# A change to a kernel

A Trainium2 kernel in Tile. Each change is traced through the code before it is run; then its result is given, and at the end why.

## The inputs

From the reference program:

~~~python
D_MODEL = 1024
BATCH = 1
SEQ = 512
DEPTH = 1
CONV_CH = 512
CONV_GROUPS = 8
CONV_K = 3
N_HEADS = 8
N_KV_GROUPS = 2
HEADS_PER_GROUP = N_HEADS // N_KV_GROUPS
HEAD_DIM = 64
ATTN_WIDTH = N_HEADS * HEAD_DIM
KV_WIDTH = N_KV_GROUPS * HEAD_DIM
MIX_WIDTH = CONV_CH + ATTN_WIDTH
ROPE_THETA = 500000.0
ROT_DIM = HEAD_DIM // 4
CMP_BLOCK = 32
CMP_STRIDE = 16
CMP_HIDDEN = 256
SLC_BLOCK = 64
SLC_TOP_N = 16
WINDOW = 512
Q_BLOCK = 128
D_FF = 2816
MACARON_W = 0.5
N_MOD = 9
IN_WIDTH = 3 * CONV_CH + ATTN_WIDTH + 6 * KV_WIDTH + 3 * N_HEADS
EPS = 1e-6
NEG = -1e30
BIG = 1e9
kernel_name = "hymba_conv_nsa_macaron_adaln"
_drawn_inputs = setup_inputs
def setup_inputs(seed: int = 0) -> dict:
    key = jax.random.key(seed)
    ks = jax.random.split(key, 32)
    f32 = jnp.float32
    def nrm(k, shape, s):
        return jax.random.normal(k, shape, f32) * s
    def gain(k, shape):
        return 1.0 + 0.02 * jax.random.normal(k, shape, f32)
    L, D = DEPTH, D_MODEL
    return {
        "x": nrm(ks[0], (BATCH, SEQ, D), 1.0),
        "c": nrm(ks[1], (BATCH, D), 1.0),
        "positions": jnp.tile(jnp.arange(SEQ, dtype=jnp.int32)[None, :], (BATCH, 1)),
        "w_ada": nrm(ks[2], (L, D, N_MOD * D), 0.5 * D ** -0.5),
        "b_ada": nrm(ks[3], (L, N_MOD * D), 0.1),
        "g_ffn1": gain(ks[4], (L, D)),
        "w1_gate": nrm(ks[5], (L, D, D_FF), D ** -0.5),
        "w1_up": nrm(ks[6], (L, D, D_FF), D ** -0.5),
        "w1_down": nrm(ks[7], (L, D_FF, D), D_FF ** -0.5),
        "g_mix": gain(ks[8], (L, D)),
        "w_in": nrm(ks[9], (L, D, IN_WIDTH), D ** -0.5),
        "conv_w": nrm(ks[10], (L, CONV_K, CONV_CH), CONV_K ** -0.5),
        "cmp_pos_k": nrm(ks[11], (L, CMP_BLOCK, HEAD_DIM), 0.5),
        "cmp_pos_v": nrm(ks[12], (L, CMP_BLOCK, HEAD_DIM), 0.5),
        "w_cmpk1": nrm(ks[13], (L, CMP_BLOCK * HEAD_DIM, CMP_HIDDEN), (CMP_BLOCK * HEAD_DIM) ** -0.5),
        "w_cmpk2": nrm(ks[14], (L, CMP_HIDDEN, HEAD_DIM), CMP_HIDDEN ** -0.5),
        "w_cmpv1": nrm(ks[15], (L, CMP_BLOCK * HEAD_DIM, CMP_HIDDEN), (CMP_BLOCK * HEAD_DIM) ** -0.5),
        "w_cmpv2": nrm(ks[16], (L, CMP_HIDDEN, HEAD_DIM), CMP_HIDDEN ** -0.5),
        "g_out_conv": gain(ks[17], (L, CONV_CH)),
        "g_out_attn": gain(ks[18], (L, ATTN_WIDTH)),
        "w_out": nrm(ks[19], (L, MIX_WIDTH, D), MIX_WIDTH ** -0.5),
        "g_ffn2": gain(ks[20], (L, D)),
        "w2_gate": nrm(ks[21], (L, D, D_FF), D ** -0.5),
        "w2_up": nrm(ks[22], (L, D, D_FF), D ** -0.5),
        "w2_down": nrm(ks[23], (L, D_FF, D), D_FF ** -0.5),
        "g_final": gain(ks[24], (D,)),
    }
def setup_inputs(seed=0):
    import zlib
    import numpy as np
    out = dict(_drawn_inputs(seed))
    spreads = {}
    factors = {'g_ffn1': 8.0,
     'g_mix': 6.878,
     'cmp_pos_k': 4.955,
     'g_out_conv': 64.0,
     'g_out_attn': 64.0,
     'g_ffn2': 23.005,
     'g_final': 8.067,
     'cmp_pos_v': 5.009}
    for name, (base, spread) in spreads.items():
        noise = np.random.default_rng([zlib.crc32(name.encode()), seed]).standard_normal(out[name].shape)
        drawn = base * np.exp(spread * noise) if base else spread * noise
        out[name] = __import__('jax').numpy.asarray(drawn.astype(out[name].dtype))
    for name, factor in factors.items():
        out[name] = (out[name] * factor).astype(out[name].dtype)
    return out
~~~

## The kernel

This version passes the check below. Parts that the changes do not touch are left out, as marked.

~~~python
import heapq
import math
from contextlib import ExitStack
import numpy as np
import concourse.bass as bass
import concourse.tile as tile
from concourse import mybir
from concourse._compat import with_exitstack
F32 = mybir.dt.float32
F32R = mybir.dt.float32r
BF16 = mybir.dt.bfloat16
I32 = mybir.dt.int32
AF = mybir.ActivationFunctionType
OP = mybir.AluOpType
AX = mybir.AxisListType
PSUM = bass.MemoryType.PSUM
P = 128
T = 512
D = 1024
DK = D // P
F = 2816
FK = F // P
FH = FK // 2
NB = T // P
HD = 64
NPAIR = 4
SCALE = HD ** -0.5
EPS = 1e-6
NEG = -1e30
NC_CMP = 31
UNIT = 1024
GRP = 3
DEBUG = False
TAU0, TAU = 9.0, 9.8
MAGIC = 1.5 * 2.0 ** 23
PI2_1 = 6.28125
PI2_2 = round((2 * math.pi - PI2_1) * 2 ** 21) / 2 ** 21
PI2_3 = 2 * math.pi - PI2_1 - PI2_2
_COLS = {}
_at = 0
for _n, _w in (("c", 8), ("b", 72), ("g1", 8), ("gm", 8), ("g2", 8), ("gf", 8), ("gc", 4), ("ga", 4),
               ("cw", 12), ("pk", 32), ("pv", 32), ("w2k", 128), ("w2v", 128)):
    _COLS[_n] = (_at, _w)
    _at += _w
N_COLS = _at
_CON = {}
_at = 0
for _n, _w in (("ident", 128), ("rot", 128), ("mask", 128), ("valid", 128), ("blk", 2), ("one", 1),
               ("freq", 1), ("sgn", 1), ("isrot", 1), ("eps", 1), ("halfpi", 1)):
    _CON[_n] = (_at, _w)
    _at += _w
N_CON = _at
class Flow:
    def __init__(self):
        self.now, self.n, self.q, self.inside = 0.0, 0, [], False
    def at(self, delay, f, *args):
        self.n += 1
        heapq.heappush(self.q, (self.now + delay, self.n, f, args))
    def chain(self, *steps):
        (delay, f), rest = steps[0], steps[1:]
        def go():
            f()
            if rest:
                self.chain(*rest)
        self.at(delay, go)
    def tick(self, cost):
        self.now += cost
        if not self.inside:
            self.run(self.now)
    def run(self, until):
        self.inside = True
        while self.q and self.q[0][0] <= until:
            t, _, f, args = heapq.heappop(self.q)
            self.now = max(self.now, t)
            f(*args)
            until = max(until, self.now) if until < 1e9 else until
        self.inside = False
    def finish(self):
        self.run(1e12)
@with_exitstack
def tile_hymba_layer(ctx: ExitStack, tc: tile.TileContext, xT, pos, cols_d, con_d, wa0, wa1, f1a, f1b, f1d,
                     wia, wib, wiv, wc1, woa, wob, f2a, f2b, f2d, out):
    nc = tc.nc
    pass
    const = ctx.enter_context(tc.tile_pool(name="const", bufs=1))
    wp = ctx.enter_context(tc.tile_pool(name="wp", bufs=4))
    hp = ctx.enter_context(tc.tile_pool(name="hp", bufs=1))
    sp = ctx.enter_context(tc.tile_pool(name="sp", bufs=2))
    ps = ctx.enter_context(tc.tile_pool(name="ps", bufs=1, space=PSUM))
    flow = Flow()
    FULL = slice(0, T)
    HALVES = (slice(0, T // 2), slice(T // 2, T))
    def bank(i, shape=(P, T)):
        return ps.tile(list(shape), F32, name=f"b{i}")
    def mm(o, lhsT, rhs, start, stop):
        n = rhs.free_size()
        nc.tensor.matmul(o, lhsT, rhs, start=start, stop=stop)
        flow.tick(max(n / 2400, 0.085) if lhsT.dtype != F32 else max(n / 600, 0.2))
    def mm3(o, w, x_, start, stop):
        n = x_[0].free_size()
        nc.tensor.matmul(o, w[0], x_[0], start=start, stop=False)
        nc.tensor.matmul(o, w[0], x_[1], start=False, stop=False)
        nc.tensor.matmul(o, w[1], x_[0], start=False, stop=stop)
        flow.tick(3 * max(n / 2400, 0.09))
    def transpose(o, i, ident):
        nc.tensor.transpose(o, i, ident)
        flow.tick(0.109)
    class Weights:
        def __init__(self, units):
            self.units, self.raw, self.tiles = units, {}, {}
            self.loaded = self.made = self.used = self.freed = 0
            self.ahead = 3
        def load(self):
            src, n = self.units[self.loaded][0], self.units[self.loaded][0].shape[-1]
            w = wp.tile([P, UNIT], F32, name="raw")
            nc.sync.dma_start(w[:, :n], src)
            self.raw[self.loaded] = w
            self.loaded += 1
        def make(self):
            src, eng = self.units[self.made]
            n = src.shape[-1]
            w = self.raw.pop(self.made)
            hi = wp.tile([P, UNIT], F32R, name="whi")
            lo = wp.tile([P, UNIT], F32R, name="wlo")
            nc.scalar.activation(hi[:, :n], w[:, :n], AF.Copy)
            eng.tensor_sub(lo[:, :n], w[:, :n], hi[:, :n].bitcast(F32))
            self.tiles[self.made] = (hi, lo)
            self.made += 1
        def pump(self):
            while self.made < min(self.freed + 4, self.used + self.ahead, len(self.units)):
                if self.loaded <= self.made:
                    self.load()
                self.make()
            while self.loaded < min(self.made + 4, len(self.units)):
                self.load()
        def next(self, keep=False):
            if not keep:
                self.freed = self.used
            i = self.used
            self.used += 1
            self.pump()
            return self.tiles[i]
        def free(self, n):
            self.freed += n
            self.pump()
    DV, PO = nc.vector, nc.gpsimd
    def ffn_units(wa, wb, wd, first):
        u = [(wa[d], first) for d in range(DK)]
        u += [(wb[f - GRP, i], DV) for f in range(GRP, FH) for i in range(2)]
        u += [(wd[0, n], DV) for n in range(FH)]
        u += [(wb[f - GRP, i], DV) for f in range(FH, FK) for i in range(2)]
        return u + [(wd[1, n], DV) for n in range(FH)]
    FILL = ["cv", "q2", "ck"] + [f"c{n}" for n in range(5)] + ["q3"] + [f"c{n}" for n in range(5, 12)]
    mix_units = [(wia[d], PO if d > 3 else DV) for d in range(DK)] + [(wiv[u], PO) for u in range(3)]
    for f in FILL:
        if f in ("cv", "ck"):
            mix_units += [(wc1[int(f == "cv"), u], PO) for u in range(4)]
        else:
            mix_units += [(wib[int(f[1:]) - 2 if f[0] == "q" else 2 + int(f[1:])], PO)]
    mix_units += [(woa[k], PO) for k in range(DK)] + [(wob[d], DV) for d in range(3)]
    W = Weights(ffn_units(f1a, f1b, f1d, PO) + mix_units + ffn_units(f2a, f2b, f2d, DV))
    col = const.tile([P, N_COLS], F32, name="col")
    con = const.tile([P, N_CON], F32, name="con")
    nc.sync.dma_start(col, cols_d)
    x = [const.tile([P, T], F32, name=f"x{d}") for d in range(DK)]
    for d in range(DK):
        (nc.scalar if d % 2 else nc.sync).dma_start(x[d], xT[d])
        if d == 0:
            nc.scalar.dma_start(con, con_d)
    def cv(n, i=0, w=1):
        a = _COLS[n][0] + i
        return col[:, a:a + w]
    def kv(n, i=0, w=None):
        a, full = _CON[n]
        return con[:, a + i:a + i + (full if w is None else w)]
    def split(src, hi, lo):
        nc.scalar.activation(hi, src, AF.Copy)
        nc.vector.tensor_sub(lo, src, hi.bitcast(F32))
    def rsqrt(v, y, u):
        n = 3
        guess = float(0x5f3759df - (n << 23) - (1 << 31))
        nc.vector.tensor_scalar(y.bitcast(I32), v.bitcast(I32), -0.5, guess, op0=OP.mult, op1=OP.add)
        for i in range(n):
            s = -0.125 * (-2.0) ** i
            nc.vector.scalar_tensor_tensor(u, y, 1.0 / (s * s), y, op0=OP.mult, op1=OP.mult)
            nc.vector.tensor_mul(u, u, v)
            nc.vector.scalar_tensor_tensor(y, u, 3.0, y, op0=OP.subtract, op1=OP.mult)
    cact = const.tile([P, DK], F32, name="cact")
    nc.scalar.activation(cact, cv("c", 0, 8), AF.Silu)
    mod = const.tile([P, 9, DK], F32, name="mod")
    am = const.tile([P, 3, DK], F32, name="am")
    gb = const.tile([P, DK], F32, name="gb")
    nc.vector.scalar_tensor_tensor(gb, cv("b", 8, 8), 1.0, cv("g1", 0, 8), op0=OP.add, op1=OP.mult)
    g8 = {0: "g1", 1: "gm", 2: "g2"}
    class Norm:
        def __init__(self, banks):
            self.s = sp.tile([P, T], F32, name="ssum", bufs=1)
            self.banks, self.rb, self.first = banks, {}, set()
        def add(self, d, ts):
            q = sp.tile([P, T], F32, name="sq")
            new = ts.start not in self.first
            self.first.add(ts.start)
            if ts == FULL:
                self.first |= {h.start for h in HALVES}
            o = self.s if new else q
            nc.scalar.activation(o[:, ts], x[d][:, ts], AF.Square)
            if not new:
                nc.vector.tensor_add(self.s[:, ts], self.s[:, ts], q[:, ts])
        def stats(self, i, ts):
            nb = (ts.stop - ts.start) // P
            self.b = bank(self.banks[i])
            v = sp.tile([P, 3, NB], F32, name="rstd")
            for t in range(nb):
                mm(self.b[:, t:t + 1], self.s[:, ts.start + t * P:ts.start + (t + 1) * P], kv("one"), True, True)
            nc.vector.tensor_scalar(v[:, 0, :nb], self.b[:, :nb], 1.0 / D, EPS, op0=OP.mult, op1=OP.add)
            rsqrt(v[:, 0, :nb], v[:, 1, :nb], v[:, 2, :nb])
            self.r = v
        def rows(self, i, ts):
            nb = (ts.stop - ts.start) // P
            for t in range(nb):
                transpose(self.b[:, t * P:(t + 1) * P], self.r[:, 1, t:t + 1].to_broadcast([P, P]), kv("ident"))
            self.rb[i] = self.b[:, :nb * P]
    hhi, hlo = {}, {}
    def build_h(s, d, ts, rb, between=lambda: None):
        if ts.start == 0:
            hhi[d] = hp.tile([P, T], F32R, name=f"hhi{d}")
            hlo[d] = hp.tile([P, T], F32R, name=f"hlo{d}")
        t = sp.tile([P, T], F32, name="tmp", bufs=3)[:, :ts.stop - ts.start]
        nc.vector.scalar_tensor_tensor(t, x[d][:, ts], am[:, s, d:d + 1], rb, op0=OP.mult, op1=OP.mult)
        sh = mod[:, 3 * s, d:d + 1]
        nc.scalar.activation(hhi[d][:, ts], t, AF.Identity, bias=sh)
        between()
        nc.vector.scalar_tensor_tensor(hlo[d][:, ts], t, sh, hhi[d][:, ts].bitcast(F32), op0=OP.add, op1=OP.subtract)
    def cols(w, j, n=P):
        return w[0][:, j * n:(j + 1) * n], w[1][:, j * n:(j + 1) * n]
    def h_of(d, ts=FULL):
        return hhi[d][:, ts], hlo[d][:, ts]
    def residual(d, a, gate, ts=FULL):
        nc.vector.scalar_tensor_tensor(x[d][:, ts], a[:, ts], gate, x[d][:, ts], op0=OP.mult, op1=OP.add)
    def in_halves(parts, norm):
        for i, ts in enumerate(HALVES):
            for d, f in parts:
                f(ts)
                norm.add(d, ts)
            flow.chain((1.7, lambda i=i, ts=ts: norm.stats(i, ts)), (3.2, lambda i=i, ts=ts: norm.rows(i, ts)))
    def first_group(s, norm):
        order = [(0, 0), (0, 1), (0, 2), (0, 3), (1, 0), (1, 1), (0, 4), (1, 2), (0, 5), (1, 3), (0, 6), (1, 4),
                 (0, 7), (1, 5), (1, 6), (1, 7)]
        accs, ws, built = {}, {}, 0
        for n, (i, d) in enumerate(order):
            while i not in norm.rb:
                assert flow.q
                flow.run(flow.q[0][0])
            while built < min(len(order), n + 3) and order[built][0] in norm.rb:
                j, e = order[built]
                build_h(s, e, HALVES[j], norm.rb[j])
                built += 1
            if i == 0:
                ws[d] = W.next(keep=d > 0)
            ts = HALVES[i]
            for j in range(6):
# ... lines 262 to 267 left out
    def project(a):
        w = W.next()
        for d in range(DK):
            mm3(a, cols(w, d), h_of(d), d == 0, d == DK - 1)
        return a
    def ffn(s, gp, accs, aside=lambda f: None):
        ghi, glo = {}, {}
        turn = [0]
        def acc():
            turn[0] += 1
            return bank((turn[0] - 1) % 6)
        def glu(f, pg, pu):
            sg = gp.tile([P, T], F32, name="sg", bufs=2)
            nc.scalar.activation(sg, pg, AF.Silu)
            g = sp.tile([P, T], F32, name="tmp", bufs=3)
            nc.vector.tensor_mul(g, sg, pu)
            ghi[f] = gp.tile([P, T], F32R, name="ghi", bufs=FH)
            glo[f] = gp.tile([P, T], F32R, name="glo", bufs=FH)
            split(g, ghi[f], glo[f])
        gate = [mod[:, 3 * s + 2, d:d + 1] for d in range(DK)]
        tiles = {}
        def part(half, d, a, ts, keep=False):
            for k in range(FH):
                u, j = divmod(d * FH + k, 8)
                if (half, u) not in tiles:
                    tiles[half, u] = W.next(keep)
                f = half * FH + k
                mm3(a[:, ts], cols(tiles[half, u], j), (ghi[f][:, ts], glo[f][:, ts]), k == 0, k == FH - 1)
            residual(d, a, gate[d], ts)
        for f in range(GRP):
            glu(f, accs[2 * f], accs[2 * f + 1])
        for f in range(GRP, FK):
            if f == FH:
                for d in range(DK):
                    part(0, d, acc(), FULL)
            pg = project(bank(6) if f == GRP else acc())
            pu = project(bank(7) if f == GRP else acc())
            glu(f, pg, pu)
            aside(f)
        norm = Norm((6, 7))
        for d in range(DK - 2):
            part(1, d, bank((d + 4) % 6), FULL)
            norm.add(d, FULL)
        a = {d: bank((d + 4) % 6) for d in (DK - 2, DK - 1)}
        in_halves([(d, lambda ts, d=d: part(1, d, a[d], ts, True)) for d in a], norm)
        return norm
    start = ctx.enter_context(ExitStack())
    ap = start.enter_context(tc.tile_pool(name="ap", bufs=2))
    wf = {}
    def load_first(d):
        wf[d] = ap.tile([P, DK, 2 * P], F32, name="wfirst", bufs=DK)
        nc.sync.dma_start(wf[d], wa0[d])
    norm = Norm((6,))
    for d in range(DK):
        load_first(d)
        if d < 4:
            W.load()
    for d in range(DK):
        norm.add(d, FULL)
    accs = {j: bank(j) for j in range(6)}
    a_of = {}
    def ada_first(d):
        w = wf.pop(d)
        a = ap.tile([P, 4, 2 * P], F32, name="afirst")
        a_of[d] = a
        for k in range(2):
            nc.scalar.activation(a[:, 2 + k], w[:, 6 + k], AF.Copy, scale=cact[:, 6 + k:7 + k])
        for k in range(6):
            o, sc = a[:, k % 2], cact[:, k:k + 1]
            if k < 2:
                nc.vector.tensor_scalar(o, w[:, k], sc, None, op0=OP.mult)
            else:
                nc.vector.scalar_tensor_tensor(o, w[:, k], sc, o, op0=OP.mult, op1=OP.add)
            if k % 2:
                yield
    def modulation(d):
        pc = bank(7, (P, 2))
        for i in range(2):
            for k in range(4):
                mm(pc[:, i:i + 1], a_of[d][:, k, i * P:(i + 1) * P], kv("one"), k == 0, k == 3)
        nc.scalar.activation(am[:, 0, d:d + 1], pc[:, 1:2], AF.Identity, scale=cv("g1", d), bias=gb[:, d:d + 1])
        nc.scalar.activation(mod[:, 0, d:d + 1], pc[:, 0:1], AF.Identity, bias=cv("b", d))
    for _ in ada_first(0):
        pass
    norm.stats(0, FULL)
    norm.rows(0, FULL)
    W.ahead = 1
    W.pump()
    modulation(0)
    for _ in ada_first(1):
        pass
    modulation(1)
    for d in range(DK):
        nxt = iter(ada_first(d + 2) if d + 2 < DK else ())
        build_h(0, d, FULL, norm.rb[0], lambda: next(nxt, None))
        for _ in nxt:
            pass
        w = W.next()
        for j in range(6):
            if j == 3 and d + 2 < DK:
                modulation(d + 2)
            mm3(accs[j], cols(w, j), h_of(d), d == 0, d == DK - 1)
    W.ahead = 3
    start.close()
    order = [2, 4, 3, 5, 7, 6, 8]
    ada_acc = [None]
    aq_exit = ExitStack()
    aq = aq_exit.enter_context(tc.tile_pool(name="aq", bufs=2))
    aw = {}
    AHEAD = 4
    def ada_load(n):
        if n < 7 * DK:
            aw[n] = aq.tile([P, D], F32, name="araw", bufs=AHEAD)
            nc.sync.dma_start(aw[n], wa1[n // DK, n % DK])
    def ada_step(n):
        i, k = divmod(n, DK)
        w = aw.pop(n)
        if k == 0:
            ada_acc[0] = aq.tile([P, D], F32, name="adaacc")
            nc.vector.tensor_scalar(ada_acc[0], w, cact[:, 0:1], None, op0=OP.mult)
        else:
            a = ada_acc[0]
            nc.vector.scalar_tensor_tensor(a, w, cact[:, k:k + 1], a, op0=OP.mult, op1=OP.add)
        ada_load(n + AHEAD)
        if k < DK - 1:
            return
        a, m, pc = ada_acc[0], order[i], bank(7, (P, DK))
        def reduce(d):
            mm(pc[:, d:d + 1], a[:, d * P:(d + 1) * P], kv("one"), True, True)
            if d < DK - 1:
                return
            nc.vector.tensor_add(mod[:, m], pc, cv("b", m * 8, 8))
            s, r = divmod(m, 3)
            if r == 1:
                nc.vector.scalar_tensor_tensor(am[:, s], mod[:, m], 1.0, cv(g8[s], 0, 8), op0=OP.add, op1=OP.mult)
            elif r == 2 and s != 1:
                nc.vector.tensor_scalar(mod[:, m], mod[:, m], 0.5, None, op0=OP.mult)
        for d in range(DK):
            flow.at(14.0 + 1.5 * d, reduce, d)
    ctab = const.tile([P, T], F32, name="ctab")
    stab = const.tile([P, T], F32, name="stab")
    def rope_tables():
        pi = aq.tile([P, T], I32, name="posi", bufs=1)
        nc.sync.dma_start(pi, bass.AP(tensor=pos.tensor, offset=pos.offset, ap=[[0, P], [1, T]]))
        yield
        ang, k, kh = ctab, stab, aq.tile([P, T], F32, name="kh", bufs=1)
# ... lines 414 to 432 left out
        nc.scalar.activation(ctab, ang, AF.Sin, scale=-1.0, bias=kv("halfpi"))
# ... lines 434 to 437 left out
    def aside1(f):
        for n in range((f - GRP) * 3, min((f - GRP) * 3 + 3, 7 * DK)):
            ada_step(n)
        if f >= FH - 3:
            next(tables, None)
    for n in range(AHEAD):
        ada_load(n)
    with tc.tile_pool(name="g0", bufs=1) as gp:
        norm = ffn(0, gp, accs, aside1)
    aq_exit.close()
    with ExitStack() as mixer:
        mx = mixer.enter_context(tc.tile_pool(name="mx", bufs=1))
        pa = mixer.enter_context(tc.tile_pool(name="pa", bufs=1))
        early = ExitStack()
        me = early.enter_context(tc.tile_pool(name="me", bufs=1))
        LO_, HI_ = slice(0, HD), slice(HD, P)
        ident = kv("ident")
        accs = first_group(1, norm)
        identb = mx.tile([P, P], BF16, name="identb")
        maskb = mx.tile([P, P], BF16, name="maskb")
        nc.gpsimd.tensor_copy(identb, ident)
        nc.gpsimd.tensor_copy(maskb, kv("mask"))
        Vh = mx.tile([P, NB, 2, 3 * HD], F32R, name="Vh")
        Vl = mx.tile([P, NB, 2, 3 * HD], F32R, name="Vl")
        for v in (Vh, Vl):
            nc.gpsimd.memset(v[:, :, :, HD:2 * HD].bitcast(F32), 0.0)
        G = mx.tile([P, NB, 24], F32, name="G")
        valid = kv("valid").rearrange("p (t n) -> p t n", t=NB)
        vneg = mx.tile([P, NB, 32], F32, name="vneg")
        nc.gpsimd.tensor_scalar(vneg, valid, 1.0, -NEG, op0=OP.subtract, op1=OP.mult)
        vcb = mx.tile([64, P], F32, name="vcb")
        nc.gpsimd.memset(vcb, 0.0)
        kcst = [mx.tile([P, 32], F32R, name=f"kcst{g}") for g in range(2)]
        kclo = [mx.tile([P, 32], F32R, name=f"kclo{g}") for g in range(2)]
# ... lines 472 to 475 left out
        def aux(shape=(P, T)):
            side[0] += 1
            return bank(4 + side[0] % 2, shape)
        def rope_raw(a):
            r = (me if zp is None else zp).tile([P, T], F32, name="raw_r", bufs=5 if zp is None else 1)
            nc.scalar.activation(r, a, AF.Copy)
            return r
        def rotate(r, then, pool=None):
            o = me.tile([P, T], F32, name="kc") if pool else pa.tile([P, T], F32, name="rope", bufs=2)
            nc.gpsimd.tensor_mul(o, r, ctab)
            def go():
                pr = aux()
                mm(pr, kv("rot"), r, True, True)
                t = sp.tile([P, T], F32, name="tmp", bufs=3)
                nc.vector.tensor_mul(t, pr, stab)
                nc.vector.tensor_add(o, o, t)
                then(o)
            return go
        def keys(src, st, lo):
            for g, h in enumerate((LO_, HI_)):
                nc.scalar.activation(st[g][LO_], src[h], AF.Copy)
                nc.scalar.activation(st[g][HI_], src[h], AF.Copy)
                nc.vector.tensor_sub(lo[g][h], src[h], st[g][h].bitcast(F32))
        K, Q = {}, {}
        def key_stack(b):
            def then(o):
                st = [mx.tile([P, T], F32R, name=f"ks{b}{g}") for g in range(2)]
                lo = mx.tile([P, T], F32R, name=f"kl{b}")
                keys(o, st, (lo, lo))
                K[b] = (st, lo)
            return then
        def query_stack(c):
            def then(o):
                Q[c] = []
                for g, (h, other) in enumerate(((LO_, HI_), (HI_, LO_))):
                    q = mx.tile([P, T], F32R, name=f"qs{g}", bufs=3)
                    nc.scalar.activation(q[h], o[h], AF.Copy)
                    nc.vector.tensor_sub(q[other], o[h], q[h].bitcast(F32))
                    Q[c].append(q)
            return then
        def blocks(src, pn, eng):
            b = me.tile([P, 16, 2, 32], F32, name="blk")
# ... lines 518 to 527 left out
            hi = me.tile([P, 16, 64], F32R, name="blkh")
            lo = me.tile([P, 16, 64], F32R, name="blkl")
            split(b.rearrange("p a g n -> p a (g n)"), hi, lo)
            return hi, lo
        def hidden(parts, o, then):
# ... lines 533 to 539 left out
            th = me.tile([64, 256], F32, name="th")
            nc.scalar.activation(th, o, AF.Tanh, scale=0.5)
            nc.vector.tensor_scalar(th, th, 0.5, 0.5, op0=OP.mult, op1=OP.add)
            h = me.tile([64, 256], F32, name="hid")
            nc.vector.tensor_mul(h, o, th)
            hT = me.tile([P, 2, 64], F32, name="hT")
            def turned():
                pt = aux((P, 2, 64))
                for j in range(2):
                    transpose(pt[:, j], h[:, j * P:(j + 1) * P], ident[:64, :64])
                nc.vector.tensor_copy(hT, pt)
# ... lines 551 to 553 left out
        def values_done(hT):
            pv = aux()
            for j in range(2):
                mm(pv[:64, :HD], hT[:, j], w2v[:, j], j == 0, j == 1)
            for g in range(2):
                nc.vector.tensor_copy(vcb[g * 32:(g + 1) * 32, g * HD:(g + 1) * HD], pv[g * 32:(g + 1) * 32, :HD])
        def keys_done(hT):
            pk = aux()
            for g in range(2):
                for j in range(2):
                    mm(pk[g * HD:(g + 1) * HD, :32], w2k[:, j], hT[:, j, g * 32:(g + 1) * 32], j == 0, j == 1)
            keys(pk[:, :32], kcst, kclo)
# ... lines 566 to 571 left out
        def rest_kw():
            rotate(r_kw, key_stack(1))()
            flow.at(2.0, rest_kc)
        def rest_kc():
            def done(o):
                kb["o"] = o
            rotate(r_kc, done, me)()
            flow.at(2.0, lambda: rotate(r_q1, query_stack(1))())
        flow.at(6.5, rest_kw)
        def ends(v, t):
            return bass.AP(tensor=v.tensor, offset=v.offset + t * 6 * HD,
                           ap=[list(v.ap[0]), [3 * HD, 2], [2 * HD, 2], [1, HD]])
# ... lines 584 to 597 left out
        def compressed(c):
# ... lines 599 to 604 left out
            e = pa.tile([P, NB, 2, 32], F32, name="ecmp")
            nc.vector.tensor_add(e, a, vneg[:, :, None, :].to_broadcast([P, NB, 2, 32]))
            m = sp.tile([P, NB, 2], F32, name="mc")
# ... lines 608 to 610 left out
            def scaled():
                nc.vector.tensor_reduce(m, e, axis=AX.X, op=OP.add)
                nc.vector.reciprocal(m, m)
                g0 = bass.AP(tensor=G.tensor, offset=G.offset + 3 * c, ap=[list(G.ap[0]), [24, NB], [12, 2]])
                nc.vector.tensor_mul(m, m, g0)
                nc.vector.tensor_mul(e, e, m[:, :, :, None].to_broadcast([P, NB, 2, 32]))
                nc.gpsimd.tensor_mul(e, e, valid[:, :, None, :].to_broadcast([P, NB, 2, 32]))
            def turned():
                pt = aux()
                for t in range(NB):
                    transpose(pt[:64, t * P:(t + 1) * P], e[:, t].rearrange("p a b -> p (a b)"), ident)
                PcT[c] = pa.tile([64, T], F32, name="PcT", bufs=1)
                nc.scalar.activation(PcT[c], pt[:64], AF.Copy)
            flow.chain((0.8, scaled), (3.2, turned))
        PcT, O, Z, yhi, ylo = {}, {}, {}, {}, {}
        def group_norm(y, gcol, n):
            q = sp.tile([P, T], F32, name="sq")
            nc.scalar.activation(q, y, AF.Square)
            v = sp.tile([P, 3, NB, 2], F32, name="rgn")
            def stats():
                pc = aux((P, NB, 2))
                for t in range(NB):
                    mm(pc[:, t], q[:, t * P:(t + 1) * P], kv("blk"), True, True)
                nc.vector.tensor_scalar(v[:, 0], pc, EPS, None, op0=OP.add)
                rsqrt(v[:, 0], v[:, 1], v[:, 2])
            def rows():
                rx = pa.tile([P, NB, 2, HD], F32, name="rx")
                nc.scalar.activation(rx, v[:, 1, :, :, None].to_broadcast([P, NB, 2, HD]), AF.Copy)
                def go():
                    rb = aux()
                    for t in range(NB):
                        transpose(rb[:, t * P:(t + 1) * P], rx[:, t].rearrange("p a b -> p (a b)"), ident)
                    nc.vector.scalar_tensor_tensor(y, y, gcol, rb, op0=OP.mult, op1=OP.mult)
                    Z[n] = y
                flow.at(0.7, go)
            flow.chain((0.8, stats), (3.0, rows))
        def scores(n):
            c, s, b = n // 4, n // 2 % 2, n % 2
            if DEBUG: print("S", n, flow.now - start_of[0])
            hs = (LO_, HI_)[s]
            (st, lo), q = K[b], Q[c][s]
            m = sp.tile([P, NB], F32, name="mx4")
            su = sp.tile([P, NB], F32, name="su4")
            A, Pr = {}, {}
            low = None
            for t in (3, 2, 1, 0):
                w = (t + 1) * P
                tt = slice(t * P, w)
                if t:
                    low = bank(4 - t)
                A[t] = a = low[:, :w] if t else low[:, 2 * P:3 * P]
                mm(a, q[:, tt], st[s][:, :w], True, False)
                mm(a, q[hs, tt], lo[hs, :w], False, False)
                mm(a[:, t * P:], identb, maskb, False, True)
            for t in (3, 2, 1, 0):
                nc.vector.tensor_reduce(m[:, t:t + 1], A[t], axis=AX.X, op=OP.max)
            nc.vector.tensor_scalar(m, m, -SCALE, None, op0=OP.mult)
            for t in (3, 2, 1, 0):
                Pr[t] = pa.tile([P, (t + 1) * P], F32, name=f"P{t}")
                nc.scalar.activation(Pr[t], A[t], AF.Exp, scale=SCALE, bias=m[:, t:t + 1],
                                     accum_out=su[:, t:t + 1])
            def scaled():
                nc.vector.reciprocal(su, su)
                nc.vector.tensor_mul(su, su, G[:, :, (s * 4 + c) * 3 + 1 + b])
                for t in (3, 2, 1, 0):
                    eng = nc.vector if t == 3 else nc.gpsimd
                    eng.tensor_scalar(Pr[t], Pr[t], su[:, t:t + 1], 0.0, op0=OP.mult, op1=OP.add)
            def turned(kbs):
                pt = aux()
                w = 0
                for k in kbs:
                    for t in range(k, NB):
                        transpose(pt[:, w:w + P], Pr[t][:, k * P:(k + 1) * P], ident)
                        w += P
                ph = pa.tile([P, T], F32R, name="PTh", bufs=3)
                pl = pa.tile([P, T], F32R, name="PTl", bufs=3)
# ... lines 687 to 708 left out
        def close_pair(c):
            mm(O["p", c], vcb, PcT[c], False, True)
            y = zp.tile([P, T], F32, name=f"z{4 + c}")
            nc.scalar.activation(y, O["p", c], AF.Copy)
            group_norm(y, cv("ga", c), 4 + c)
# ... lines 714 to 717 left out
        for f in FILL:
            mmb[0] += 1
            a = bank((7, 0)[mmb[0] % 2])
            if f in ("cv", "ck"):
                hidden(vb["v"] if f == "cv" else kb["k"], a[:64, :256], values_done if f == "cv" else keys_done)
                if f == "cv":
                    while "o" not in kb:
                        flow.run(flow.q[0][0])
                    kb["k"] = blocks(kb["o"], "pk", nc.gpsimd)
                continue
            if f[0] == "q":
                project(a)
                flow.at(1.0, rotate(rope_raw(a), query_stack(int(f[1]))))
                continue
            if zp is None:
                flow.run(flow.now + 4)
                early.close()
                zp = mixer.enter_context(tc.tile_pool(name="zp", bufs=1))
                U = zp.tile([P, T + 2], F32, name="U")
# ... lines 737 to 739 left out
            if i == 0:
                conv["c"] = zp.tile([P, T], F32, name="ccx")
                nc.scalar.activation(conv["c"], a, AF.Copy)
            elif i == 1:
                nc.vector.tensor_mul(U[:, 2:], conv["c"], a)
                conv["v"] = v = zp.tile([P, T], F32, name=f"z{j}")
                nc.vector.tensor_scalar(v, U[:, 0:T], cv("cw", j), None, op0=OP.mult)
                for k in (1, 2):
                    nc.vector.scalar_tensor_tensor(v, U[:, k:k + T], cv("cw", 4 * k + j), v, op0=OP.mult, op1=OP.add)
            else:
                nc.vector.tensor_mul(conv["v"], conv["v"], a)
                group_norm(conv["v"], cv("gc", j), j)
        def operands(n):
            while n not in Z:
                flow.run(flow.q[0][0])
            yhi[n] = hp.tile([P, T], F32R, name=f"hhi{n}")
            ylo[n] = hp.tile([P, T], F32R, name=f"hlo{n}")
            split(Z[n], yhi[n], ylo[n])
        KORD = (0, 1, 2, 4, 5, 6, 7, 3)
        gate = [mod[:, 5, d:d + 1] for d in range(DK)]
        norm = Norm((6, 7))
        if DEBUG: print("fillers end", flow.now - start_of[0], len(flow.q))
        operands(KORD[0])
        operands(KORD[1])
        while 15 not in O:
            flow.run(flow.q[0][0])
        if DEBUG: print("attention end", flow.now - start_of[0], len(flow.q))
        accs = [bank(i) for i in (0, 7, 1, 2, 3)]
        for i, k in enumerate(KORD):
            if i + 2 < DK:
                operands(KORD[i + 2])
            w = W.next()
            for d in range(5):
                mm3(accs[d], cols(w, d), (yhi[k], ylo[k]), i == 0, i == DK - 1)
        flow.finish()
        for d in range(5):
            residual(d, accs[d], gate[d])
            norm.add(d, FULL)
        def mixed(d, a, w, ts):
            for i, k in enumerate(KORD):
                mm3(a[:, ts], cols(w, i), (yhi[k][:, ts], ylo[k][:, ts]), i == 0, i == DK - 1)
            residual(d, a, gate[d], ts)
        mixed(5, bank(0), W.next(), FULL)
        norm.add(5, FULL)
        last = [(6, bank(4), W.next()), (7, bank(5), W.next(keep=True))]
        in_halves([(d, lambda ts, d=d, a=a, w=w: mixed(d, a, w, ts)) for d, a, w in last], norm)
    accs = first_group(2, norm)
    with tc.tile_pool(name="g2", bufs=1) as gp:
        norm = ffn(2, gp, accs)
        flow.finish()
        for i, ts in enumerate(HALVES):
            for d in range(DK):
                o = sp.tile([P, T // 2], F32, name="tmp", bufs=3)
                nc.vector.scalar_tensor_tensor(o, x[d][:, ts], cv("gf", d), norm.rb[i], op0=OP.mult, op1=OP.mult)
                nc.sync.dma_start(out[d][:, ts], o)
def _ffn_layout(wg, wu, wd):
    g = wg.reshape(DK, P, FK, P)
    u = wu.reshape(DK, P, FK, P)
    gu = np.stack([g, u], axis=3)
    first = gu[:, :, :GRP].reshape(DK, P, GRP * 2 * P)
    rest = gu[:, :, GRP:].transpose(2, 3, 1, 0, 4).reshape(FK - GRP, 2, P, DK * P)
    dn = wd.reshape(2, FH, P, DK, P)
    dn = dn.transpose(0, 3, 1, 2, 4).reshape(2, DK * FH // 8, 8, P, P)
    dn = dn.transpose(0, 1, 3, 2, 4).reshape(2, DK * FH // 8, P, 8 * P)
    return first, rest, dn
def _layout(i):
    a = {k: np.asarray(v) for k, v in i.items()}
    r = {}
    r["xT"] = a["x"][0].T.reshape(DK, P, T)
    r["pos"] = a["positions"].reshape(T)
    def vec(v):
        return v.reshape(-1, P).T
    perm = np.concatenate([np.r_[c * HD:(c + 1) * HD, (c + 4) * HD:(c + 5) * HD] for c in range(NPAIR)])
    def pose(p):
        q = p.reshape(16, 2, HD).transpose(2, 1, 0).reshape(HD, 32)
        return np.concatenate([q, q])
    def w2(w):
        return w.reshape(2, P, HD).transpose(1, 0, 2).reshape(P, 2 * HD)
    cw = a["conv_w"][0].reshape(3 * 4, P).T
    r["cols"] = np.concatenate([
        vec(a["c"][0]), vec(a["b_ada"][0]), vec(a["g_ffn1"][0]), vec(a["g_mix"][0]), vec(a["g_ffn2"][0]),
        vec(a["g_final"]), vec(a["g_out_conv"][0]), vec(a["g_out_attn"][0][perm]), cw,
        pose(a["cmp_pos_k"][0]), pose(a["cmp_pos_v"][0]), w2(a["w_cmpk2"][0]), w2(a["w_cmpv2"][0])], axis=1)
    con = np.zeros((P, N_CON), np.float32)
    def put(n, v):
        s, w = _CON[n]
        con[:, s:s + w] = v
    p = np.arange(P)
    put("ident", np.eye(P, dtype=np.float32))
    rot = np.zeros((P, P), np.float32)
    freq = np.zeros((P, 1), np.float32)
    sgn = np.zeros((P, 1), np.float32)
    fr = np.power(np.float32(500000.0), np.float32(-2.0) * np.arange(8, dtype=np.float32) / np.float32(16))
    for b in (0, HD):
        for d in range(8):
            rot[b + d + 8, b + d] = 1.0
            rot[b + d, b + d + 8] = 1.0
            freq[b + d] = freq[b + d + 8] = fr[d]
            sgn[b + d], sgn[b + d + 8] = -1.0, 1.0
    put("rot", rot)
    put("freq", freq)
    put("sgn", sgn)
    put("isrot", np.abs(sgn))
    put("mask", np.where(p[None, :] > p[:, None], np.float32(NEG), np.float32(0)))
    t = (np.arange(NB)[None, :] * P + p[:, None])[:, :, None]
    n = np.arange(32)[None, None, :]
    put("valid", ((n * 16 + 31 <= t) & (n < NC_CMP)).astype(np.float32).reshape(P, NB * 32))
    put("blk", (p[:, None] // HD == np.arange(2)[None, :]).astype(np.float32) / np.float32(HD))
    put("one", 1.0)
    put("eps", EPS)
    put("halfpi", np.float32(math.pi / 2))
    r["con"] = con
    wa = a["w_ada"][0]
    first = wa.reshape(DK, P, 9, DK, P)[:, :, :2]
    r["wa0"] = first.transpose(3, 1, 0, 2, 4).reshape(DK, P, DK, 2 * P)
    r["wa1"] = wa.reshape(DK, P, 9, D)[:, :, [2, 4, 3, 5, 7, 6, 8]].transpose(2, 0, 1, 3)
    r["f1a"], r["f1b"], r["f1d"] = _ffn_layout(a["w1_gate"][0], a["w1_up"][0], a["w1_down"][0])
    r["f2a"], r["f2b"], r["f2d"] = _ffn_layout(a["w2_gate"][0], a["w2_up"][0], a["w2_down"][0])
    wi = a["w_in"][0]
    q0 = 3 * 512
    k0 = q0 + 512
    wq = wi[:, q0:k0][:, perm]
    kcol = {m: wi[:, k0 + j * P:k0 + (j + 1) * P] for j, m in enumerate(("kc", "vc", "ks", "vs", "kw", "vw"))}
    fa = np.concatenate([kcol["ks"], wq[:, :P], kcol["vc"], kcol["kw"], kcol["kc"], wq[:, P:2 * P]], axis=1)
    r["wia"] = fa.reshape(DK, P, 6 * P)
    parts = [wq[:, 2 * P:3 * P], wq[:, 3 * P:]]
    for j in range(4):
        for m in (1, 2, 0):
            parts.append(wi[:, m * 512 + j * P:m * 512 + (j + 1) * P])
    r["wib"] = np.stack([w.reshape(DK, P, P).transpose(1, 0, 2).reshape(P, DK * P) for w in parts])
    wv = np.concatenate([kcol["vs"], kcol["vw"], wi[:, k0 + 6 * P:]], axis=1)
    wv = wv.reshape(DK, P, 280)
    r["wiv"] = np.stack([wv[[u, min(u + 1, DK - 1), min(u + 2, DK - 1)]].transpose(1, 0, 2).reshape(P, 3 * 280)
                         for u in (0, 3, 6)])
    r["wc1"] = np.stack([a[n][0].reshape(4, 4, P, 256).transpose(0, 2, 1, 3).reshape(4, P, 1024)
                         for n in ("w_cmpk1", "w_cmpv1")])
    wo = a["w_out"][0]
    wo = np.concatenate([wo[:512], wo[512:][perm]], axis=0).reshape(DK, P, DK, P)
    wo = wo[[0, 1, 2, 4, 5, 6, 7, 3]]
    r["woa"] = wo[:, :, :5].reshape(DK, P, 5 * P)
    r["wob"] = wo[:, :, 5:].transpose(2, 1, 0, 3).reshape(3, P, D)
    return r
_NAMES = ["xT", "pos", "cols", "con", "wa0", "wa1", "f1a", "f1b", "f1d", "wia", "wib", "wiv", "wc1", "woa", "wob",
          "f2a", "f2b", "f2d"]
def kernel(**inputs):
# ... lines 885 to 891 left out
    for name in _NAMES:
        v = np.ascontiguousarray(laid[name])
        arrays[f"in_{name}_dram"] = v
        args.append(nc.dram_tensor(f"in_{name}_dram", v.shape, _mybir.dt.from_np(v.dtype),
                                   kind="ExternalInput").ap())
    args.append(nc.dram_tensor("out_0_dram", (DK, P, T), F32, kind="ExternalOutput").ap())
# ... lines 898 to 903 left out
~~~

## The check

Each version is built for the chip and then run in the instruction-level simulator with its race detector on. The run must end, and the outputs must be finite and agree with the reference within bounds. A version can fail by a data race, a semaphore race, a deadlock, NaN or inf, wrong values, a read of memory that it has not written, or a refusal by the build. The simulator fills memory that was never written with NaN and refuses most reads of bytes that still belong to an earlier tile. Tile gives a tile its slot at its first write; tiles of one tag take their slots in the order in which the code first writes them, while other ready work may be reordered; a deadlock over slots is found when the kernel is built.

## Change 1, to the kernel above

~~~diff
--- before.py
+++ after.py
@@ -30,7 +30,6 @@
 NC_CMP = 31
 UNIT = 1024
 GRP = 3
-DEBUG = False
 TAU0, TAU = 9.0, 9.8
 MAGIC = 1.5 * 2.0 ** 23
 PI2_1 = 6.28125
@@ -38,14 +37,15 @@
 PI2_3 = 2 * math.pi - PI2_1 - PI2_2
 _COLS = {}
 _at = 0
-for _n, _w in (("c", 8), ("b", 72), ("g1", 8), ("gm", 8), ("g2", 8), ("gf", 8), ("gc", 4), ("ga", 4),
+for _n, _w in (("c", 8), ("g1", 8), ("b", 72), ("gm", 8), ("g2", 8), ("gf", 8), ("gc", 4), ("ga", 4),
                ("cw", 12), ("pk", 32), ("pv", 32), ("w2k", 128), ("w2v", 128)):
     _COLS[_n] = (_at, _w)
     _at += _w
 N_COLS = _at
+SOON = 88
 _CON = {}
 _at = 0
-for _n, _w in (("ident", 128), ("rot", 128), ("mask", 128), ("valid", 128), ("blk", 2), ("one", 1),
+for _n, _w in (("ident", 128), ("one", 1), ("sel", 4), ("rot", 128), ("mask", 128), ("valid", 128), ("blk", 2),
                ("freq", 1), ("sgn", 1), ("isrot", 1), ("eps", 1), ("halfpi", 1)):
     _CON[_n] = (_at, _w)
     _at += _w
@@ -81,7 +81,6 @@
 def tile_hymba_layer(ctx: ExitStack, tc: tile.TileContext, xT, pos, cols_d, con_d, wa0, wa1, f1a, f1b, f1d,
                      wia, wib, wiv, wc1, woa, wob, f2a, f2b, f2d, out):
     nc = tc.nc
-    pass
     const = ctx.enter_context(tc.tile_pool(name="const", bufs=1))
     wp = ctx.enter_context(tc.tile_pool(name="wp", bufs=4))
     hp = ctx.enter_context(tc.tile_pool(name="hp", bufs=1))
@@ -161,12 +160,8 @@
     W = Weights(ffn_units(f1a, f1b, f1d, PO) + mix_units + ffn_units(f2a, f2b, f2d, DV))
     col = const.tile([P, N_COLS], F32, name="col")
     con = const.tile([P, N_CON], F32, name="con")
-    nc.sync.dma_start(col, cols_d)
+    nc.sync.dma_start(col[:, :SOON], cols_d[:, :SOON])
     x = [const.tile([P, T], F32, name=f"x{d}") for d in range(DK)]
-    for d in range(DK):
-        (nc.scalar if d % 2 else nc.sync).dma_start(x[d], xT[d])
-        if d == 0:
-            nc.scalar.dma_start(con, con_d)
     def cv(n, i=0, w=1):
         a = _COLS[n][0] + i
         return col[:, a:a + w]
@@ -317,56 +312,61 @@
     def load_first(d):
         wf[d] = ap.tile([P, DK, 2 * P], F32, name="wfirst", bufs=DK)
         nc.sync.dma_start(wf[d], wa0[d])
-    norm = Norm((6,))
+    norm = Norm((6, 7))
+    load_first(0)
+    for i, ts in enumerate(HALVES):
+        for d in range(DK):
+            nc.sync.dma_start(x[d][:, ts], xT[d][:, ts])
+        if i == 0:
+            nc.sync.dma_start(con[:, :P + 5], con_d[:, :P + 5])
     for d in range(DK):
-        load_first(d)
         if d < 4:
             W.load()
-    for d in range(DK):
-        norm.add(d, FULL)
-    accs = {j: bank(j) for j in range(6)}
+        if d:
+            load_first(d)
+    nc.sync.dma_start(col[:, SOON:], cols_d[:, SOON:])
+    nc.sync.dma_start(con[:, P + 5:], con_d[:, P + 5:])
     a_of = {}
     def ada_first(d):
         w = wf.pop(d)
-        a = ap.tile([P, 4, 2 * P], F32, name="afirst")
-        a_of[d] = a
+        a_of[d] = a = ap.tile([P, 3, 2 * P], F32, name="afirst")
         for k in range(2):
-            nc.scalar.activation(a[:, 2 + k], w[:, 6 + k], AF.Copy, scale=cact[:, 6 + k:7 + k])
+            nc.scalar.activation(a[:, 1 + k], w[:, 6 + k], AF.Copy, scale=cact[:, 6 + k:7 + k])
+        nc.gpsimd.tensor_add(a[:, 1], a[:, 1], a[:, 2])
         for k in range(6):
-            o, sc = a[:, k % 2], cact[:, k:k + 1]
-            if k < 2:
+            o, sc = a[:, 0], cact[:, k:k + 1]
+            if k < 1:
                 nc.vector.tensor_scalar(o, w[:, k], sc, None, op0=OP.mult)
             else:
                 nc.vector.scalar_tensor_tensor(o, w[:, k], sc, o, op0=OP.mult, op1=OP.add)
-            if k % 2:
-                yield
+        nc.gpsimd.tensor_add(a[:, 0], a[:, 0], a[:, 1])
     def modulation(d):
         pc = bank(7, (P, 2))
         for i in range(2):
-            for k in range(4):
-                mm(pc[:, i:i + 1], a_of[d][:, k, i * P:(i + 1) * P], kv("one"), k == 0, k == 3)
+            mm(pc[:, i:i + 1], a_of[d][:, 0, i * P:(i + 1) * P], kv("one"), True, True)
         nc.scalar.activation(am[:, 0, d:d + 1], pc[:, 1:2], AF.Identity, scale=cv("g1", d), bias=gb[:, d:d + 1])
         nc.scalar.activation(mod[:, 0, d:d + 1], pc[:, 0:1], AF.Identity, bias=cv("b", d))
-    for _ in ada_first(0):
-        pass
-    norm.stats(0, FULL)
-    norm.rows(0, FULL)
+    ada_first(0)
+    for i, ts in enumerate(HALVES):
+        for d in range(DK):
+            norm.add(d, ts)
+        norm.stats(i, ts)
+        norm.rows(i, ts)
+        if i == 0:
+            modulation(0)
     W.ahead = 1
     W.pump()
-    modulation(0)
-    for _ in ada_first(1):
-        pass
-    modulation(1)
+    accs = {j: bank(j) for j in range(6)}
     for d in range(DK):
-        nxt = iter(ada_first(d + 2) if d + 2 < DK else ())
-        build_h(0, d, FULL, norm.rb[0], lambda: next(nxt, None))
-        for _ in nxt:
-            pass
+        if d + 1 < DK:
+            ada_first(d + 1)
         w = W.next()
-        for j in range(6):
-            if j == 3 and d + 2 < DK:
-                modulation(d + 2)
-            mm3(accs[j], cols(w, j), h_of(d), d == 0, d == DK - 1)
+        for i, ts in enumerate(HALVES):
+            build_h(0, d, ts, norm.rb[i])
+            for j in range(6):
+                mm3(accs[j][:, ts], cols(w, j), h_of(d, ts), d == 0 and i == 0, d == DK - 1 and i == 1)
+        if d + 1 < DK:
+            modulation(d + 1)
     W.ahead = 3
     start.close()
     order = [2, 4, 3, 5, 7, 6, 8]
@@ -646,7 +646,6 @@
             flow.chain((0.8, stats), (3.0, rows))
         def scores(n):
             c, s, b = n // 4, n // 2 % 2, n % 2
-            if DEBUG: print("S", n, flow.now - start_of[0])
             hs = (LO_, HI_)[s]
             (st, lo), q = K[b], Q[c][s]
             m = sp.tile([P, NB], F32, name="mx4")
@@ -758,12 +757,10 @@
         KORD = (0, 1, 2, 4, 5, 6, 7, 3)
         gate = [mod[:, 5, d:d + 1] for d in range(DK)]
         norm = Norm((6, 7))
-        if DEBUG: print("fillers end", flow.now - start_of[0], len(flow.q))
         operands(KORD[0])
         operands(KORD[1])
         while 15 not in O:
             flow.run(flow.q[0][0])
-        if DEBUG: print("attention end", flow.now - start_of[0], len(flow.q))
         accs = [bank(i) for i in (0, 7, 1, 2, 3)]
         for i, k in enumerate(KORD):
             if i + 2 < DK:
@@ -817,7 +814,7 @@
         return w.reshape(2, P, HD).transpose(1, 0, 2).reshape(P, 2 * HD)
     cw = a["conv_w"][0].reshape(3 * 4, P).T
     r["cols"] = np.concatenate([
-        vec(a["c"][0]), vec(a["b_ada"][0]), vec(a["g_ffn1"][0]), vec(a["g_mix"][0]), vec(a["g_ffn2"][0]),
+        vec(a["c"][0]), vec(a["g_ffn1"][0]), vec(a["b_ada"][0]), vec(a["g_mix"][0]), vec(a["g_ffn2"][0]),
         vec(a["g_final"]), vec(a["g_out_conv"][0]), vec(a["g_out_attn"][0][perm]), cw,
         pose(a["cmp_pos_k"][0]), pose(a["cmp_pos_v"][0]), w2(a["w_cmpk2"][0]), w2(a["w_cmpv2"][0])], axis=1)
     con = np.zeros((P, N_CON), np.float32)
@@ -846,6 +843,7 @@
     put("valid", ((n * 16 + 31 <= t) & (n < NC_CMP)).astype(np.float32).reshape(P, NB * 32))
     put("blk", (p[:, None] // HD == np.arange(2)[None, :]).astype(np.float32) / np.float32(HD))
     put("one", 1.0)
+    put("sel", (p[:, None] == 32 * np.arange(4)[None, :]).astype(np.float32))
     put("eps", EPS)
     put("halfpi", np.float32(math.pi / 2))
     r["con"] = con
~~~

### Trace

1. The hunks in diff order.
 - `DEBUG = False` and the `DEBUG` prints go, and so does `pass`.
 - `_COLS` moves `g1` ahead of `b`. `SOON = 88` is added, and `r["cols"]` is reordered.
 - `_CON` moves `one` behind `ident` and adds `sel` of width 4, with a matching `put("sel", ...)`.
 - The loads of `col`, `con` and `x` are split into pieces and moved.
 - `Norm((6,))` becomes `Norm((6, 7))`, with statistics per half.
 - `ada_first` stops being a generator. `afirst` shrinks to `[P, 3, 2 * P]`, with two gpsimd adds.
 - `modulation` runs one matmul per column into `bank(7, (P, 2))`.
 - The first projection loop works by halves, with `start` and `stop` depending on `i`. `modulation(d + 1)` now runs at the end of trip `d`.

2. Column layouts. `c` takes 0..7, `g1` 8..15 and `b` 16..87, so the first piece of 88 columns holds exactly those three. The host concatenates `c`, `g_ffn1`, `b_ada` in that order, and the remaining names keep their order. For `con`, `ident` is 0..127, `one` is 128 and `sel` is 129..132. The piece `con[:, :P + 5]` is 133 columns and ends after `sel`. The second pieces, `col[:, SOON:]` and `con[:, P + 5:]`, cover the rest. `gb` reads `cv("b", 8, 8)`, columns 24..31, inside the first piece. Every column has a writer ahead of its reader in the code, and `put` uses `_CON` by name. No printed line uses `DEBUG` any more, and `sel` has no printed reader.

3. Does any `x` or `wfirst` read lack its writer? `load_first(0)` runs first, then the eight first halves of `x`, the `con` piece, and the eight second halves. After that `W.load()` runs for `d < 4` and `load_first(d)` for 1..7. `wfirst` has `bufs=DK`, eight slots for eight tiles. `raw` has four slots for four loads. All of these are written in the code before `ada_first` or `norm.add` reads them, and Tile puts the waits in.

4. `Norm.add` by halves. For `HALVES[0]`, `self.first` is empty, so d=0 writes `self.s[:, 0:256]` and d=1..7 square into `q` and add. For `HALVES[1]`, start 256 is not in the set, so d=0 writes `self.s[:, 256:512]`. `stats` uses `nb = 2`, and each of its two matmuls reads one 128-column slice already written. `self.b` and `self.r` are replaced for the second half, but `rows(0)` has already stored `self.rb[0]`. That part is sound.

5. `ada_first`. Planes 1 and 2 are written by the scalar engine, and gpsimd adds plane 2 into plane 1. Plane 0 is started at k=0 by `tensor_scalar` and accumulated for k=1..5. Gpsimd then adds plane 1 to plane 0. All eight `k` terms are counted once. Every operand is in SBUF, so the gpsimd rule against PSUM is not touched. `modulation` sums plane 0 over partitions with `kv("one")`, giving the same value as the four former matmuls. `afirst` has two slots. At trip `d`, `ada_first(d + 1)` needs the slot of `d - 1`, whose reader `modulation(d - 1)` comes earlier in the code.

6. Could the halves in `accs[j]` lose each other's partial sums? At d=0, i=0 the first matmul has `start` true. The Trainium skill's PSUM page says this clears the written bits of the whole 2 KiB bank on the quadrants written. At d=0, i=1 every matmul has `start` false: the first finds columns 256..511 clear and overwrites, and the next two add. At d=1..7 both halves add. At d=7 only i=1 carries `stop`, which that page says has no observable effect. The arithmetic stands.

7. Who holds bank 7, and when? `bank(7)` is `ps.tile(..., name="b7")` in a pool with `bufs=1`, so tag `b7` has one slot. The new order of its tiles is:
 - tile A: `modulation(0)`, called at `i == 0`, read by two activations;
 - tile B: `norm.stats(1, ts)`, through `self.banks[1] == 7`, filled by `rows(1, ts)` and kept as `norm.rb[1] = self.b[:, :256]`;
 - tile C: `modulation(1)` at the end of trip d=0;
 - further tiles for `modulation(2)` to `modulation(7)`.
 A is released after its two activations, neither of which depends on B, so B gets the slot.

8. Is B finished before C is first written? B's readers are `build_h(0, d, ts, norm.rb[i])` at i=1, for every d from 0 to 7. Its multiply reads `rb` from PSUM directly: `scalar_tensor_tensor(t, x[d][:, ts], am[:, s, d:d + 1], rb, ...)`. After trip d=0 seven reads of B remain. C's first write, the matmul into `pc[:, 0:1]`, cannot take the slot until all accessors of B, the d=7 read included, are done.

9. Can those remaining reads run without C? The d=1 read of B takes `am[:, 0, 1:2]` as its scalar. Its only writer is the activation in `modulation(1)` that reads `pc[:, 1:2]`, which is C. So C waits for the release of B; B waits for `build_h(0, 1, HALVES[1], ...)`; that waits for `am[:, 0, 1]`; and `am[:, 0, 1]` waits for C. The circle closes.

10. Does any reordering or spare room break it? Every edge is a data or slot dependency, so priority cannot move one. PSUM has 8 banks: `accs` use tags b0..b5, `norm.rb[0]` uses b6 and B holds b7. The `(P, 2)` shape of C does not help, since it shares tag `b7`. In the earlier version the norm used only bank 6, for the full width, and bank 7 served `modulation` alone, so each modulation tile was freed by its own two activations. The added bank in `Norm((6, 7))` creates the conflict.

11. Remaining places. `build_h` allocates `hhi{d}` at start 0 only and writes each half before its matmul reads it. `norm.rb[0]` in b6 is not claimed again inside this loop, so bank 6 has no such cycle. `first_group` is partly left out, but the cycle does not pass through it.

12. Forecast: the layouts, the accumulation flags and the sums all hold. The slot cycle on `b7` between `norm.rb[1]` and `modulation(1)` is certain on every schedule, and it should be met at build time, before any value is computed. The expected failure is a deadlock.

Verdict before the run: it deadlocks (chance of passing: 3 in 100).

### Result

The version deadlocked.

~~~text
DeadlockException: Deadlock detected!
Tile b7_305 (needed by I-306, InstMatmult from kernel.py::96) is waiting for a slot of tag 'b7' (without tag= or offset=, a tile's tag is its name) of pool 'ps' (bufs=1); all of that tag's slots are held by b7_213.
Tile afirst_378 (needed by I-379, InstActivation from kernel.py::334) is waiting for a slot of tag 'afirst' (without tag= or offset=, a tile's tag is its name) of pool 'ap' (bufs=2); all of that tag's slots are held by afirst_242, afirst_310.
Tile whi_525 (needed by I-527, InstActivation from kernel.py::124) is waiting for a slot of tag 'whi' (without tag= or offset=, a tile's tag is its name) of pool 'wp' (bufs=4); all of that tag's slots are held by whi_253, whi_321, whi_389, whi_457.
Tile raw_529 (needed by I-530, InstDMACopy from kernel.py::115) is waiting for a slot of tag 'raw' (without tag= or offset=, a tile's tag is its name) of pool 'wp' (bufs=4); all of that tag's slots are held by raw_257, raw_325, raw_393, raw_461.
If the tiles on a line above must be live at the same time, raise bufs= for their tag or give some of them another tag.
  line 896, in kernel: with _tile.TileContext(nc) as tc:
~~~

## Trying a fix

Steps 7 to 9 found this: in the first line b7_213 is norm.rb[1] and b7_305 the tile of modulation(1), first written by I-306. The afirst, whi and raw lines are its backlog. Both normalisation halves must share b6, leaving b7 to modulation.

~~~diff
--- before.py
+++ after.py
@@ -204,9 +204,11 @@
         def stats(self, i, ts):
             nb = (ts.stop - ts.start) // P
-            self.b = bank(self.banks[i])
+            self.at = at = ts.start if len(self.banks) == 1 else 0
+            if at == 0:
+                self.b = bank(self.banks[i])
             v = sp.tile([P, 3, NB], F32, name="rstd")
             for t in range(nb):
-                mm(self.b[:, t:t + 1], self.s[:, ts.start + t * P:ts.start + (t + 1) * P], kv("one"), True, True)
-            nc.vector.tensor_scalar(v[:, 0, :nb], self.b[:, :nb], 1.0 / D, EPS, op0=OP.mult, op1=OP.add)
+                mm(self.b[:, at + t:at + t + 1], self.s[:, ts.start + t * P:ts.start + (t + 1) * P], kv("one"), True, True)
+            nc.vector.tensor_scalar(v[:, 0, :nb], self.b[:, at:at + nb], 1.0 / D, EPS, op0=OP.mult, op1=OP.add)
             rsqrt(v[:, 0, :nb], v[:, 1, :nb], v[:, 2, :nb])
             self.r = v
@@ -214,6 +216,7 @@
             nb = (ts.stop - ts.start) // P
             for t in range(nb):
-                transpose(self.b[:, t * P:(t + 1) * P], self.r[:, 1, t:t + 1].to_broadcast([P, P]), kv("ident"))
-            self.rb[i] = self.b[:, :nb * P]
+                o = self.b[:, self.at + t * P:self.at + (t + 1) * P]
+                transpose(o, self.r[:, 1, t:t + 1].to_broadcast([P, P]), kv("ident"))
+            self.rb[i] = self.b[:, self.at:self.at + nb * P]
     hhi, hlo = {}, {}
     def build_h(s, d, ts, rb, between=lambda: None):
@@ -313,5 +316,5 @@
         wf[d] = ap.tile([P, DK, 2 * P], F32, name="wfirst", bufs=DK)
         nc.sync.dma_start(wf[d], wa0[d])
-    norm = Norm((6, 7))
+    norm = Norm((6,))
     load_first(0)
     for i, ts in enumerate(HALVES):
~~~

One b6 tile holds both halves in columns 0..255 and 256..511, so each b7 tile is freed by its own two activations. The second half's start flags clear written bits, not the first half's data, and nothing there accumulates. Two-bank norms keep offset 0. The remaining risk is a fault hidden by the deadlock, chiefly in the split accumulation of accs, whose second half starts without a start flag; a pass is likely. Chance of passing: 85 in 100.

The patched version passed the check.

The pass confirms that with `Norm((6,))` and offset columns the build no longer stops on `b7`, and that the split accumulation in `accs` gives values within bounds; the patched version was not run on a chip. The patch cures the fault. It gives up a bank per half: first-half reads of `b6` now wait for the second half's statistics and transposes. Sharing `b6` is not the only way out, as "must share b6" says: copying `norm.rb[1]` to SBUF before `modulation(1)` would also end the reads of its PSUM tile early, though that is untested.

## Why change 1 failed

The deciding rule: a tile whose first write finds all slots of its tag held has to wait, as the message puts it, and where the tag has `bufs=1` its one slot is free only after the last access of its holder. No reordering by Tile of the code as written can help when one of those reads needs the waiting tile's result.

Before the change, `Norm((6,))` with full-width statistics kept the long-lived rows in `b6`, so `b7` served only `modulation` in this phase, and two activations freed each of its tiles.

On a chip. The build stops while the instructions are being ordered, so no program exists and nothing reaches a chip.

The trace in hindsight. Steps 7 to 9 decided it: the order of the `b7` tiles, the seven reads left after trip d=0, and the circle through `am[:, 0, 1:2]`. Step 8 leaves one earlier reader of B out of its list, the `tensor_scalar` in `stats`; the circle does not turn on it. Step 10 rightly found no spare tag. The message confirms the tag, the single slot and the stop during the build; that the waiter is `modulation(1)` comes from the code. Step 11 touched the left-out part of `first_group` but rested nothing on it. The patched version keeps the split loads, the reordered columns and the `start`/`stop` flags by halves, so its pass agrees with steps 2, 3, 5 and 6 and with the sums by halves of step 4 in the simulator. It does not try step 4's replacement of `self.b` in this norm, since both halves now share one tile.

To carry over. When a change gives a tile that is read throughout a loop a tag whose slots can all be held, in PSUM or in SBUF, check whether a later tile of that tag, left without a slot, must be written to produce an operand of the remaining reads.
